# A change to a kernel

A Trainium2 kernel in raw Bass. Each change is traced through the code before it is run; then its result is given, and at the end why.

## The inputs

From the reference program:

~~~python
D_MODEL = 1024
BATCH = 1
SEQ = 512
DEPTH = 1
N_META = 16
RWKV_HEAD_DIM = 64
RWKV_HEADS = D_MODEL // RWKV_HEAD_DIM
RWKV_WIDTH = RWKV_HEADS * RWKV_HEAD_DIM
DECAY_LORA = 64
AAA_LORA = 64
GATE_LORA = 160
RWKV_LN_EPS = 64e-5
DIFF_HEAD_DIM = 64
DIFF_HEADS = D_MODEL // (2 * DIFF_HEAD_DIM)
DIFF_V_DIM = 2 * DIFF_HEAD_DIM
DIFF_QK_WIDTH = 2 * DIFF_HEADS * DIFF_HEAD_DIM
DIFF_V_WIDTH = DIFF_HEADS * DIFF_V_DIM
ROPE_THETA = 500000.0
ROPE_DIM = DIFF_HEAD_DIM // 4
D_FF = 4 * D_MODEL
N_BRANCH = 2
Q_BLOCK = 128
NORM_EPS = 1e-5
SUBLN_EPS = 1e-5
RWKV_COLS = 3 * RWKV_WIDTH + DECAY_LORA + AAA_LORA + GATE_LORA
DIFF_COLS = 2 * DIFF_QK_WIDTH + DIFF_V_WIDTH
GATE_COLS = N_BRANCH * D_MODEL
N_IN = RWKV_COLS + DIFF_COLS + GATE_COLS
_first_inputs = first_inputs
_narrow_inputs = first_inputs
CHUNK = 64
GDN_HEADS = 4
GDN_DK = 128
GDN_DV = 128
CONV_W = 4
GLA_HEADS = 4
GLA_DK = 64
GLA_DV = 128
GLA_RANK = 16
GLA_NORMALIZER = 16.0
HGRN_HEADS = 4
HGRN_EXPAND = 128
def setup_inputs(seed=0):
    out = dict(first_inputs(seed))
    for name, value in second_inputs(seed + 1).items():
        if name != "x":
            out[name + "_2"] = value
    for name, value in third_inputs(seed + 2).items():
        if name != "x":
            out[name + "_3"] = value
    return out
def setup_inputs(seed=0):
    import zlib
    import numpy as np
    out = dict(_drawn_inputs(seed))
    spreads = {}
    factors = {'gdn_dt_bias_2': 5.397,
     'norm_gain_3': 8.0,
     'b_forget_3': 8.0,
     'fox_qk_gain_3': 8.0,
     'moba_qk_gain_3': 8.0,
     'swa_qk_gain_3': 8.0,
     'sinks_3': 64.0,
     'rel_bias_3': 8.0}
    for name, (base, spread) in spreads.items():
        noise = np.random.default_rng([zlib.crc32(name.encode()), seed]).standard_normal(out[name].shape)
        drawn = base * np.exp(spread * noise) if base else spread * noise
        out[name] = __import__('jax').numpy.asarray(drawn.astype(out[name].dtype))
    for name, factor in factors.items():
        out[name] = (out[name] * factor).astype(out[name].dtype)
    return out
~~~

## The kernel

This version passes the check below. Parts that the changes do not touch are left out, as marked.

~~~python
import math
import numpy as np
import concourse.bass as bass
from concourse import mybir
F32 = mybir.dt.float32
F32R = mybir.dt.float32r
BF16 = mybir.dt.bfloat16
ALU = mybir.AluOpType
ACT = mybir.ActivationFunctionType
AXX = mybir.AxisListType.X
MUL, ADD, SUB, MAX, MIN = ALU.mult, ALU.add, ALU.subtract, ALU.max, ALU.min
RING = 5
# ... lines 13 to 18 left out
LATE = ("u1", "u2", "u4", "u8", "u16", "u32", "u64", "l1", "pl1", "pu1", "pu2", "pu4", "pu8", "pu16", "pid",
        "rst128", "sel16", "oh")
def constants():
    i = np.arange(128)
    c = {}
    c["ident"] = np.eye(128)
# ... lines 25 to 31 left out
        same = (i[:, None] // (2 * l)) == (i[None, :] // (2 * l))
# ... lines 33 to 35 left out
    for n in ("l1", "u1", "u2", "u4", "u8", "u16", "id"):
        full = np.eye(128, dtype=np.float32) if n == "id" else c[n]
        pk = np.concatenate([full[32 * b:32 * b + 32, 32 * b:32 * b + 32] for b in range(4)], 0)
# ... lines 39 to 41 left out
    pos = np.arange(T1, dtype=np.float32)
    inv = np.float32(500000.0) ** (-np.arange(0, 16, 2, dtype=np.float32) / np.float32(16))
    ang = pos[:, None] * inv.astype(np.float32)[None, :]
    cos, sin = np.ones((128, T1)), np.zeros((128, T1))
    rot = np.zeros((128, 128))
# ... lines 47 to 53 left out
    m = np.ones((128, T1)); m[:, ::CH] = 0
    c["rst88"] = m
    m = np.ones((128, T2)); m[:, ::128] = 0
    c["rst128"] = m
# ... lines 58 to 63 stand in the diff
    large = np.minimum(16 + (lr * np.float32(16)).astype(np.int32), 31)
    bk = np.where(d < 16, d, large)
    oh = np.zeros((128, 512 + 128))
    oh[bk[511 - d], d] = 1.0
    c["oh"] = oh[:, :512]
    return {k: v.astype(np.float32) for k, v in c.items()}
# ... lines 70 to 76 left out
def pack_params(I):
    P = {}
    def vec(name, a):
        a = np.asarray(a, np.float32).reshape(-1)
        P[name] = a.reshape(-1, 128).T
    def rows(name, a):
        a = np.asarray(a, np.float32)
        z = np.zeros((128, a.shape[1]), np.float32)
        z[:a.shape[0]] = a
        P[name] = z
    def rep(name, a):
        P[name] = np.broadcast_to(np.asarray(a, np.float32).reshape(1, -1), (128, np.asarray(a).size))
    P["w2a2"] = np.concatenate([np.asarray(I["rwkv_w2"])[0], np.asarray(I["rwkv_a2"])[0]], 0)
    g2 = np.asarray(I["rwkv_g2"])[0]
    P["g2a"] = g2[:128]
    rows("g2b", g2[128:])
    vec("nmix", I["norm_mix_w"])
    mu = np.asarray(I["rwkv_mu"], np.float32).reshape(-1)
    vec("mu", mu[:3072])
    vec("muwa", mu[3072:3200])
    vec("mug", np.concatenate([mu[3200:3360], np.zeros(96, np.float32)]))
# ... lines 98 to 106 left out
    conv = np.asarray(I["gdn_conv_2"])[0]
    P["conv"] = conv.reshape(4, 12, 128).transpose(2, 1, 0).reshape(128, 48)
# ... lines 109 to 112 left out
    rows("glaw2", np.asarray(I["gla_w2_2"])[0])
    vec("glab2", I["gla_b2_2"])
    vec("lb", I["hgrn_lb_logits_2"])
# ... lines 116 to 122 stand in the diff
    rep("sinks", I["sinks_3"])
    rows("relb", I["rel_bias_3"])
    return {k: np.ascontiguousarray(v, np.float32) for k, v in P.items()}
def tiles(w):
    k, n = w.shape
    w = w.reshape(k // 128, 128, n // 128, 128).transpose(2, 1, 0, 3)
    return [t.reshape(128, -1) for t in w]
def pack_weights(I):
    A = lambda n: np.asarray(I[n], np.float32).reshape(np.asarray(I[n]).shape[-2:]) if np.asarray(I[n]).ndim == 3 else np.asarray(I[n], np.float32)
    out = []
    w = A("w_in")
    pad = np.concatenate([w[:, 3072:3360], np.zeros((1024, 96), np.float32)], 1)
# ... lines 135 to 150 left out
    at = {}
# ... lines 152 to 154 left out
        at[n] = w[:, off:off + s]
        off += s
    small = np.concatenate([at["lr"], np.zeros((1024, 16), np.float32), at["be"], at["dt"], np.zeros((1024, 88), np.float32)], 1)
# ... lines 158 to 172 left out
    wg, wu, wd = [np.asarray(I[n])[0] for n in ("w_gate_2", "w_up_2", "w_down_2")]
    for group in range(4):
        experts = range(4 * group, 4 * group + 4)
        for e in experts:
            both_w = np.concatenate([wg[e], wu[e]], 1)
            out += [np.concatenate([both_w[256 * q:256 * q + 128], both_w[256 * q + 128:256 * q + 256]], 1) for q in range(4)]
        for e in experts:
            out += [wd[e, 0:128], wd[e, 128:256]]
    w = A("w_in_3")
    at, off = {}, 0
    for n, s in zip("fq fk fv ff fg mq mk mv mg sq sk sv sg wq wk wv wg".split(),
# ... lines 184 to 190 stand in the diff
        for p in range(2):
            out += [a[g + "q"][p], a[g + "k"][p], a[g + "v"][p], a[g + "g"][p]]
    for p in range(2):
        out += [a["sq"][p], a["sk"][p], a["sv"][p], a["sg"][p]]
    out += [a["wv"][0]]
    for p in range(2):
        kp = at["wk"][:, 64 * p:64 * p + 64]
        out += [a["wq"][p], tiles(np.concatenate([kp, kp], 1))[0], a["wg"][p]]
# ... lines 199 to 203 left out
def slots():
    group = np.arange(4)
    line = np.concatenate([np.arange(256), np.tile(128 * group - 1, 4), np.tile(384 - 128 * group, 4)])
    row0 = (np.arange(128) * NSLABS + N1 + 89).reshape(128, 1) * np.ones((1, 4))
    return np.concatenate([np.broadcast_to(line, (128, 288)), row0], 1)
def layout(inputs):
    I = {k: np.asarray(v) for k, v in inputs.items()}
    x = np.concatenate([I["meta_tokens"], I["x"][0]], 0)
    xT = x.T.reshape(8, 128, T1).transpose(1, 0, 2).reshape(128, 8 * T1)
# ... lines 213 to 229 left out
    def at(self, *event):
        sem, n = self.known[event] if self.known else ("con", 1)
        return self.sem(sem), n
# ... lines 233 to 240 left out
    def wait_ge(self, sem, n):
        if self.seen.get(sem.num, 0) < n:
            self.settle()
            self.seen[sem.num] = n
            self.eng.wait_ge(sem, n)
# ... lines 246 to 254 left out
    def apart(self):
        self.alone = True
        return self
# ... lines 258 to 317 left out
class Scalar(Engine):
    table = None
# ... lines 320 to 325 left out
    def act(self, out, a, f, *event, bias=0.0, scale=1.0, accum=None):
        self.tables(f)
        self.own(self.ready().activation(out, a, f, bias=bias, scale=scale, accum_out=accum), event)
    def inv_root(self, out, a, *event, bias, scale=1.0):
        self.apart().act(out, a, ACT.Ln, bias=bias, scale=scale)
# ... lines 331 to 333 left out
class Vector(Engine):
    def tt(self, out, a, b, op, *event):
        self.own(self.ready().tensor_tensor(out, a, b, op), event)
    def ts(self, out, a, s1, s2, op0, op1, *event):
        if op1 is None:
            self.own(self.ready().tensor_scalar(out, a, s1, None, op0), event)
        else:
            self.own(self.ready().tensor_scalar(out, a, s1, s2, op0, op1), event)
    def stt(self, out, a, s, b, op0, op1, *event):
        self.own(self.ready().scalar_tensor_tensor(out=out, in0=a, scalar=s, in1=b, op0=op0, op1=op1), event)
    def cp(self, out, a, *event):
        self.own(self.ready().tensor_copy(out, a), event)
    def ms(self, out, v, *event):
        self.own(self.ready().memset(out, v), event)
    def rec(self, out, a, *event):
        self.own(self.ready().reciprocal(out, a), event)
    def red(self, out, a, op, *event, neg=False):
        self.own(self.ready().tensor_reduce(out, a, AXX, op, negate=neg), event)
    def scan(self, out, d0, d1, *event):
        self.own(self.ready().tensor_tensor_scan(out, d0, d1, 0.0, MUL, ADD), event)
# ... lines 354 to 357 left out
class Tensor(Engine):
    def __init__(self, nc, eng, book, ps, ring, ident):
        super().__init__(nc, eng, book, "pe")
        self.ps, self.ring, self.ident = ps, ring, ident
# ... lines 362 to 382 left out
    def mm(self, out, l, r, start=True, stop=True, skip=False):
        self.last_ins = self.eng.matmul(out, l, r, start=start, stop=stop, skip_group_check=skip)
# ... lines 385 to 393 left out
    def colsum(self, event, emptied, ones, srcs, T, of=()):
# ... lines 395 to 402 left out
    def mm3(self, outs, wh, wl, xh, xl, first, last):
        hw = xh.shape[1] // len(outs)
        for i, (a, x) in enumerate(((wh, xh), (wh, xl), (wl, xh))):
            for j, o in enumerate(outs):
                self.mm(o, a, x[:, j * hw:(j + 1) * hw], first and i == 0, last and i == 2)
def view(ps, b, n, T, m0=0, m1=128):
# ... lines 409 to 413 left out
class Memory:
    def __init__(self, nc, arena, ring, at):
        self.nc, self.arena, self.top, self.at, self.made = nc, arena, 0, at, {}
# ... lines 417 to 423 left out
    def rounded(self, ap, width):
        name, c0, n = ap.tensor.name, ap.offset, ap.shape[1]
        out = []
        for c in range(c0, c0 + n, width):
            if (name, c, width) not in self.made:
                self.made[name, c, width] = self.nc.alloc_sbuf_tensor_at(
                    f"{name}_{c}_{width}", [128, width], F32R, offset=self.at[name] + 4 * c)
            out.append(self.made[name, c, width])
        return out
# ... lines 433 to 439 left out
    def __init__(self, K, name, offs, hi, behind=None):
        self.name, self.offs, self.behind = name, offs, behind
        self.highs, self.lows, self.after, self.then = 0, 0, [], None
# ... lines 443 to 464 left out
    A = K.A
# ... lines 466 to 475 left out
    V = K.V
# ... lines 477 to 481 left out
HALF = SLAB // 2
def pe_half(K, run, off):
    P, i = K.P, len(run.offs)
# ... lines 485 to 525 left out
    P = K.P
# ... lines 527 to 532 left out
    P, T, todo = K.P, xh[0].shape[1], []
# ... lines 534 to 542 left out
    P, T = K.P, src.shape[1]
    P.wait_ge(*K.book.at(*of))
    P.mm(K.ps[:, 512 * b:512 * b + T], K.c["ones"], src, k == 0, k == 7)
def pe_lin3(K, run, i, emptied, xh, xl, of=(), nk=8, x0=0):
    P, T = K.P, xh[0].shape[1]
# ... lines 548 to 556 left out
def pe_lin(K, off, done, emptied, x, T, m=128, of=()):
    P = K.P
# ... lines 559 to 568 left out
def out_of(K, n, T, *emptied, m0=0, m1=128):
    return view(K.ps, K.book.get(("bank",) + emptied, 0), n, T, m0, m1)
def bank_of(K, *emptied):
    return K.book.get(("bank",) + emptied, 0)
def act_squares(K, name, x, sq, T, of=()):
    A = K.A
# ... lines 575 to 578 left out
def pe_sum8(K, name, sq, T, of=None):
# ... lines 580 to 582 left out
    A, n = K.A, 2 if T > 512 else 1
# ... lines 584 to 586 left out
def dve_rms(K, name, x, wcol, out, T, rs, o0=0):
    V = K.V
# ... lines 589 to 591 left out
def pe_lnorm(K, name, x, sq, T, of=()):
    P = K.P
# ... lines 594 to 596 left out
    V, n = K.V, 1
# ... lines 598 to 606 left out
    V = K.V
# ... lines 608 to 615 left out
    V = K.V
# ... lines 617 to 627 left out
    M, T, m = K.mem, T1, Bag()
    m.base = M.top
    m.hh, m.h = M(8 * T), M(8 * T)
    m.hh_r, m.h_r = M.rounded(m.hh, T), M.rounded(m.h, T)
    m.wr = Run(K, "heads", [], [])
    m.mark = M.top
    m.hres, m.sq, m.rs = M(8 * T), M(8 * T), M(T)
    late, M.limit = M.limit, M.arena.shape[1]
    M.top = m.mark
# ... lines 637 to 642 left out
    m.at, m.bt = m.pads[0][:, 0:T], m.pads[1][:, 0:T]
# ... lines 644 to 654 left out
    d.q, d.k, d.t1, d.t2, d.V, d.O = M(T), M(T), M(T), M(T), M(5 * 128), M(T)
    d.P = [M(T) for _ in range(4)]
    d.aw = [M(512) for _ in range(2)]
    d.am, d.sc = M(256), M(64)
# ... lines 659 to 670 left out
    M.limit = late
    M.top = m.mark
    m.hx_r, m.lx_r = [[q[:, META:T] for q in x] for x in (m.hh_r, m.h_r)]
    T = T2
    m.orw, m.od, m.oyh, m.oy, m.odh = [M(8 * T) for _ in range(5)]
    M.top = (max(M.top, unit) + 7) // 8 * 8
# ... lines 677 to 683 left out
    M.top = m.mark + 8 * T
# ... lines 685 to 694 left out
    M.top = m.base + 8 * 512
# ... lines 696 to 706 left out
def blk(K, b, ci, rows=slice(0, CH), w=CH):
    o = 512 * (b + ci // 3) + (ci % 3) * w
    return K.ps[rows, o:o + w]
def part(K, b, ci, k, n, w=32):
    return K.ps[k:k + n, 512 * b + w * ci:512 * b + w * ci + w]
def pe_rwkv(K, m):
    P, at, ps, p, c, T = K.P, K.book.at, K.ps, K.p, K.c, T1
    for i, rows in enumerate((128, 128, 32)):
# ... lines 715 to 741 left out
        for n, (R, done, emptied) in enumerate(((slice(0, 64), "rw_w", "rw_e"), (slice(64, 128), "rw_a", "rw_as"))):
# ... lines 743 to 768 left out
    def parked():
        for k in range(3, PARKED):
            for g in range(2):
                b = P.bank(1, "parked", g, k)
                P.keep(b)
                for half in range(2):
                    wh, wl, done = pe_half(K, m.wr, (59 + 3 * k + g) * SLAB + half * HALF)
                    for kk in range(4):
                        kx = 4 * half + kk
# ... lines 778 to 959 left out
    P.place = None
    def gate(g, k):
        b = P.bank(1, "gate", g, k)
        P.keep(b)
        for half in range(2):
            wh, wl, done = pe_half(K, m.wr, (59 + 3 * k + g) * SLAB + half * HALF)
            for kk in range(4):
                kx = 4 * half + kk
# ... lines 968 to 983 left out
def act_rwkv(K, m, gk):
    A, at, ps, p, T = K.A, K.book.at, K.ps, K.p, T1
# ... lines 986 to 990 left out
    for i, rows in enumerate((128, 128, 32)):
# ... lines 992 to 1019 left out
        A.apart().act(m.e, m.cum, ACT.Exp, scale=EH)
# ... lines 1021 to 1024 left out
    def parked():
        A.wait_ge(*at("rw_khat", 7))
        for n in range(2 * (PARKED - 3)):
# ... lines 1028 to 1035 left out
            here = m.park[n % len(m.park)]
            A.apart().copy(here, out_of(K, 1, T2, "parked", g, k), "parked", g, k)
            A.ready().dma_start(gk[:, T2 * n:T2 * n + T2], here).then_inc(*K.book.up("gate_out", ("gate_out", n), by=16))
# ... lines 1039 to 1122 left out
    A.place = None
# ... lines 1124 to 1136 left out
    V, at, ps, p, c, T = K.V, K.book.at, K.ps, K.p, K.c, T1
# ... lines 1138 to 1152 left out
    for i, (mu, rows) in enumerate(((p["muwa"][:, 0:1], 128), (p["mug"][:, 0:1], 128), (p["mug"][:, 1:2], 32))):
# ... lines 1154 to 1302 left out
    V.place = None
# ... lines 1304 to 1316 left out
    P, at, ps, c, T, d = K.P, K.book.at, K.ps, K.c, T1, m.df
# ... lines 1318 to 1333 left out
        W = q0 + qw
# ... lines 1335 to 1381 left out
    for hd in range(8):
# ... lines 1383 to 1408 left out
def act_diff(K, m):
    A, at, ps, c, T, d = K.A, K.book.at, K.ps, K.c, T1, m.df
    def scores(hd, i):
        q0, qw = TK[i]
        W = q0 + qw
        nb = 2 if W > 512 else 1
        for sub in range(2):
            m0 = 512 * bank_of(K, "df_exp", hd, i, sub) + (496 if nb == 2 else 0)
            sc = d.sc[0:qw, 6 * i + 3 * sub:6 * i + 3 * sub + 3]
# ... lines 1418 to 1437 left out
    for hd in range(8):
# ... lines 1439 to 1470 left out
def dve_diff(K, m):
    V, at, ps, c, p, T, d, lam = K.V, K.book.at, K.ps, K.c, K.p, T1, m.df, m.lam
    def scores(hd, i):
        q0, qw = TK[i]
        W = q0 + qw
        nb = 2 if W > 512 else 1
        sc = [d.sc[0:qw, 6 * i + 3 * sub:6 * i + 3 * sub + 3] for sub in range(2)]
        Pt = [d.P[2 * (i % 2) + sub][0:qw, 0:W] for sub in range(2)]
# ... lines 1479 to 1500 left out
    for hd in range(8):
# ... lines 1502 to 1526 left out
    G, at, T = K.G, K.book.at, T1
# ... lines 1528 to 1569 left out
    A, at, T = K.A, K.book.at, T2
# ... lines 1571 to 1598 left out
    A, xs, T = K.A, m.orw[:, k * T2:k * T2 + T2], T2
# ... lines 1600 to 1603 left out
    V, at, T = K.V, K.book.at, T2
# ... lines 1605 to 1646 left out
    V = K.V
# ... lines 1648 to 1650 left out
    G, at, T = K.G, K.book.at, T2
# ... lines 1652 to 1665 left out
def pe_mlp(K, m):
    P, at, T = K.P, K.book.at, T2
    i = 0
    for half in range(2):
# ... lines 1670 to 1674 left out
        for k in range(8):
            b = P.bank(1, "h3", half, k)
            outs = [K.ps[:, 512 * b:512 * b + T]]
            for g in range(2):
                wh, wl = pe_weights(K, m.wm, i)
                for kk in range(8):
                    kx = 8 * g + kk
                    P.wait_ge(*at("H_split", half, kx))
# ... lines 1683 to 1701 left out
    A, at, T = K.A, K.book.at, T2
# ... lines 1703 to 1724 left out
    A, S = K.A, slice(k * T2, k * T2 + T2)
# ... lines 1726 to 1731 left out
    A, xs = K.A, m.orw[:, k * T2:k * T2 + T2]
# ... lines 1733 to 1736 left out
    V, at, T, p = K.V, K.book.at, T2, K.p
# ... lines 1738 to 1761 left out
    V, S = K.V, slice(k * T2, k * T2 + T2)
# ... lines 1763 to 1778 left out
    V, T = K.V, T1
# ... lines 1780 to 1795 left out
    M, T, m = K.mem, T2, Bag()
    m.x, m.start = x, M.top
    m.h, m.O, m.rs = M(8 * T), M(12 * T), M(T)
# ... lines 1799 to 1804 left out
    U.q, U.k, U.v, U.g, U.er, U.D, U.DT, U.A, U.AT, U.XT = [M(T) for _ in range(10)]
    U.M, U.VB, U.KB, U.KS, U.qi, U.u, U.wT, U.n0, U.n1 = [M(T) for _ in range(9)]
# ... lines 1807 to 1810 left out
    W = Bag()
    W.q, W.k, W.cum, W.E, W.Q, W.Kz, W.ks, W.la = [x[:, i * T:i * T + T] for i in range(8)]
    W.t0, W.t1, W.n0, W.n1, W.n2 = [M(T) for _ in range(5)]
    m.W = W
    m.V, m.Gt, m.acc = [M(T) for _ in range(2)], [M(T) for _ in range(2)], [M(T) for _ in range(2)]
    m.Sg, m.el = [M(128) for _ in range(2)], M(8)
    m.L = {n: M(4) for n in ("m", "e", "r", "lb", "om", "llb", "l1")}
    M.top = (M.top + 7) // 8 * 8
    m.spare, m.sg = M.top, m.rs
    m.hh = [M(T) for _ in range(6)] + [K.c["rst88"][:, 0:T], K.c["oh"]]
    m.hh_r = [M.rounded(q, T)[0] for q in m.hh]
# ... lines 1822 to 1824 left out
    M.top = mark
    m.Oh, m.bg = M(12 * T), M(24 * T)
    assert M.top <= m.spare
    m.h_r, m.O_r, m.Oh_r, m.y_r = [M.rounded(q, T) for q in (m.h, m.O, m.Oh, x)]
    m.wb = Run(K, "branches", [(w0 + 46 * SLAB + k * (SLAB + 512), 512) for k in range(24)] + run_of(w0 + 81 * SLAB, 8),
               wh)
    M.top = mark
# ... lines 1832 to 1843 left out
    m.R = {n: M(64) for n in ("sc", "sel", "gs", "tmp", "f", "kp", "w", "cnt")}
# ... lines 1845 to 1852 left out
    M.top = m.start
# ... lines 1854 to 1872 left out
J4 = [slice(128 * j, 128 * j + 128) for j in range(4)]
# ... lines 1874 to 1887 left out
def pe_mixers(K, m):
    P, at, ps, c, p, T, U, W = K.P, K.book.at, K.ps, K.c, K.p, T2, m.U, m.W
    w0 = N1 * SLAB
    s16 = c["sel16"].rearrange("p (e j) -> p e j", e=16)
    def bk(b):
        return ps[:, 512 * b:512 * b + 512]
    def glin(off, done, emptied):
        b = P.bank(1, *emptied)
        P.keep(b)
        for half in range(2):
            wh, wl, over = pe_half(K, m.wx, off + half * HALF)
            for k in range(4):
                kx = 4 * half + k
# ... lines 1901 to 1922 left out
        for I in I4:
# ... lines 1924 to 1928 left out
    for half in range(2):
        wh, wl, over = pe_half(K, m.wx, w0 + half * HALF)
        qh, ql, q_over = pe_half(K, m.wx, w0 + SLAB + half * HALF)
        for k in range(4):
            kx = 4 * half + k
            P.wait_ge(*at("normed", "ln0", kx))
# ... lines 1935 to 1946 left out
        P.last_ins = P.eng.transpose(bk(b)[:, 24:32], m.LR[32:40, J4[3]], c["ident"][32:40, 32:40])
# ... lines 1948 to 1960 left out
        for hd in range(4):
# ... lines 1962 to 2154 left out
    def gates():
        for i in range(24):
            b = P.bank(1, "b_gate", i)
            P.keep(b)
            for half in range(2):
                wh, wl, over = pe_half(K, m.wx, w0 + 45 * SLAB + i * (SLAB + 512) + half * HALF)
                for k in range(4):
                    kx = 4 * half + k
# ... lines 2163 to 2172 left out
    A, at, ps, c, p, T, U, W, G = K.A, K.book.at, K.ps, K.c, K.p, T2, m.U, m.W, m.G
    def bk(*emptied):
        b = bank_of(K, *emptied)
        return ps[:, 512 * b:512 * b + 512]
# ... lines 2177 to 2211 left out
        for hd in range(4):
# ... lines 2213 to 2337 left out
        A.act(x, x, ACT.Exp, scale=-1.0)
# ... lines 2339 to 2403 left out
    V, at, ps, c, p, T, U, W, G = K.V, K.book.at, K.ps, K.c, K.p, T2, m.U, m.W, m.G
    def bk(*emptied):
        b = bank_of(K, *emptied)
        return ps[:, 512 * b:512 * b + 512]
# ... lines 2408 to 2442 left out
        for hd in range(4):
# ... lines 2444 to 2656 left out
    G, at, W = K.G, K.book.at, m.W
# ... lines 2658 to 2675 left out
GATE_PART = (0, 1, 2, 2, 3, 3, 3, 3)
# ... lines 2677 to 2692 left out
    A, at, T = K.A, K.book.at, T2
# ... lines 2694 to 2708 left out
    V, at, T = K.V, K.book.at, T2
# ... lines 2710 to 2747 left out
def pool_branches(K, m, bg):
    G, at, T = K.G, K.book.at, T2
# ... lines 2750 to 2753 left out
    for n in range(4):
        k0, k1 = GATE_PART.index(n), 8 - GATE_PART[::-1].index(n)
# ... lines 2756 to 2761 left out
def pe_experts(K, m):
    P, at, ps, c, T = K.P, K.book.at, K.ps, K.c, T2
    def bk(b):
        return ps[:, 512 * b:512 * b + 512]
# ... lines 2766 to 2804 left out
    def rows(b):
        P.wait_ge(*at("r_w4"))
        o, S = P.bank(1, "e_rows", b), slice(128 * (b % 2), 128 * (b % 2) + 128)
        for n, w in enumerate((m.w4h, m.w4l)):
            for j in range(4):
                P.mm(bk(o)[:, 0:4], m.hot_r[j][:, S], w[:, 4 * j:4 * j + 4], n == 0 and j == 0, n == 1 and j == 3)
        P.did("e_rowed", b)
# ... lines 2812 to 2876 left out
    A, at, T = K.A, K.book.at, T2
# ... lines 2878 to 2932 left out
    V, at, T, R, p = K.V, K.book.at, T2, m.R, K.p
# ... lines 2934 to 3002 left out
    V, at, R, p = K.V, K.book.at, m.R, K.p
# ... lines 3004 to 3025 left out
def dve_slots(K, m, pos):
    V, at, R, p = K.V, K.book.at, m.R, K.p
# ... lines 3028 to 3031 left out
    for j in range(1, 4):
        before, here, all_ = cu[:, 12 + 4 * j:16 + 4 * j], cu[:, 4 * j:4 * j + 4], cu[:, 16 + 4 * j:20 + 4 * j]
# ... lines 3034 to 3044 left out
    V.apart().stt(o3, upto[:, 0:4].unsqueeze(1).to_broadcast([128, 4, 4]), 128.0, m.slots["over"].rearrange("p (j g) -> p j g", g=4), MUL, ADD)
# ... lines 3046 to 3049 left out
    V.red(pos, over.rearrange("p (j g) -> p j g", g=4), ADD)
def dve_shares(K, m):
    V, at, R, p = K.V, K.book.at, m.R, K.p
    cu, pos, row = R["cnt"][:, 0:32], R["cnt"][:, 48:52], R["cnt"][:, 52:55]
    upto, which = R["gs"][:, 21:24], R["gs"][:, 32:44]
    for j in range(3):
        V.apart().ts(which[:, 4 * j:4 * j + 3], upto, j + 0.5, None, ALU.is_lt, None)
        V.red(row[:, j:j + 1], which[:, 4 * j:4 * j + 3], ADD)
        V.stt(row[:, j:j + 1], row[:, j:j + 1], 24.0, m.slots["row"], MUL, ADD)
    V.cp(m.place[:, 0:7], R["cnt"][:, 48:55], "r_place")
# ... lines 3060 to 3070 left out
    V.tt(R["w"], R["kp"], R["sc"], MUL)
    w3 = R["w"].rearrange("p (j e) -> p j e", e=16)
    V.red(R["tmp"][:, 24:28], w3, ADD)
    V.rec(R["tmp"][:, 28:32], R["tmp"][:, 24:28])
    V.tt(w3, w3, R["tmp"][:, 28:32].unsqueeze(2).to_broadcast([128, 4, 16]), MUL)
# ... lines 3076 to 3081 left out
def pool_experts(K, m, table, wall, slots, yd):
    G, at = K.G, K.book.at
    G.wait_ge(*at("end", "dve", "branches"))
    G.ready().dma_start(m.slot, slots).then_inc(*K.book.up("r_slots", ("r_slots",), by=16))
    table()
    G.wait_ge(*at("r_place"))
    by_row = wall.rearrange("p (s c) -> (p s) c", c=SLAB)
    before = emptied_by(K, K.P.slabs)
# ... lines 3090 to 3107 left out
def act_block2(K, m, bg, yd):
    K.A.wait_ge(*K.book.at("end", "dve", "block1"))
    A, at, T = K.A, K.book.at, T2
    act_squares(K, "ln0", m.x, m.O, T, [("centred", "ln0", k) for k in range(8)])
    A.apart().wait_ge(*at("spread"))
    A.apart().inv_root(m.rs, m.rs, "root", "ln0", bias=0.0)
    for k in range(8):
        A.wait_ge(*at("ln0_g", k))
        A.act(m.hh_r[k][:], m.x[:, k * T:k * T + T], ACT.Identity, "ln0_hi", k, bias=K.p["ln0_b"][:, k:k + 1])
# ... lines 3117 to 3119 left out
def dve_block2(K, m):
    K.V.wait_ge(*K.book.at("con_late"))
    V, at, T = K.V, K.book.at, T2
# ... lines 3123 to 3125 left out
    V.apart().stt(m.rs, out_of(K, 1, T, "root", "ln0"), 1.0 / 1024, m.floor, MUL, ADD, "spread")
    V.wait_ge(*at("root", "ln0"))
    for k in range(9):
        if k < 8:
            xs = m.x[:, k * T:k * T + T]
            V.apart().stt(xs, xs, K.p["ln0_g"][:, k:k + 1], m.rs, MUL, MUL, "ln0_g", k)
        if k:
            V.wait_ge(*at("ln0_hi", k - 1))
            V.stt(m.h_r[k - 1][:], m.x[:, (k - 1) * T:k * T], K.p["ln0_b"][:, k - 1:k], m.hh_r[k - 1][:], ADD, SUB, "normed", "ln0", k - 1)
    dve_mixers(K, m)
    dve_branches(K, m)
    dve_experts(K, m)
def pool_block2(K, m, bg, table, wall, slots, yd):
# ... lines 3139 to 3144 stand in the diff
    m.x, m.start = x, M.top
    m.h, m.y, m.rs, m.small = M(8 * T), M(8 * T), M(T), M(32)
    m.C4, m.Cn, m.Z4 = M(T), M(T), [M(T) for _ in range(3)]
    m.table = [M(512 if i < 4 else 256) for i in range(8)]
# ... lines 3149 to 3151 left out
        o += 640 if i < 4 else 384
    for _ in range(2):
        d = Bag()
        d.q, d.k, d.V, d.g, d.s0, d.s1, d.P0, d.P1, d.t0, d.t1, d.t2, d.t3 = [M(T) for _ in range(12)]
# ... lines 3156 to 3162 stand in the diff
    m.hh_r, m.yh_r = [M.rounded(q, T)[0] for q in m.hh], [M.rounded(q, T)[0] for q in m.Lk + m.Zk]
    m.wz = Run(K, "fx", [], [])
    m.gain = {n: m.small[:, i:i + 1] for i, n in enumerate(("fox", "moba", "swa"))}
    M.top = m.start
# ... lines 3167 to 3171 left out
def keys_of(kind, i):
    k0 = max(0, i - 1) if kind == "swa" else 0
    return k0, 128 * (i + 1 - k0)
# ... lines 3175 to 3188 left out
def pe_tables(K):
    P = K.P
    P.wait_ge(*K.book.at("con_oh"))
    for i in range(8):
        b = P.bank(1, "tb_v", i)
        P.mm(K.ps[:, 512 * b:512 * b + 512], K.p["relb"][0:32, i:i + 1].to_broadcast([32, 128]), K.c["oh"][0:32])
# ... lines 3195 to 3200 left out
def dve_no_tables(K, m):
    for i in range(8):
        K.V.apart().ms(m.vec[i][:, 512:640] if i < 4 else m.vec[i], -1e30, *(("tb_none",) if i == 7 else ()))
def dve_tables(K, m):
    for i in range(0, 8, 2):
        K.V.wait_ge(*K.book.at("tb_mm", i))
        K.V.cp(*of_table(K, m, i), "tb_v", i)
def of_table(K, m, i):
    v, b = m.vec[i], out_of(K, 1, 512, "tb_v", i)
    return (v[:, 0:512], b) if i < 4 else (v[:, 128:256], b[:, 384:512])
# ... lines 3211 to 3217 stand in the diff
        b = P.bank(1, *emptied)
        P.keep(b)
        for half in range(2):
            wh, wl, over = pe_half(K, m.wz, off + half * HALF)
            for k in range(4):
                kx = 4 * half + k
                P.mm3([bk(b)], wh(k), wl(k), m.hh_r[kx], m.h_r[kx], kx == 0, kx == 7)
# ... lines 3225 to 3231 left out
    def turned(t):
        P.wait_ge(*at("fx_vt", t))
        b = P.bank(1, "fx_v", t)
        for J in J4:
# ... lines 3236 to 3247 left out
    def softmax_pair(t):
        kind, (d, V, vcol), hd = KIND[t], of_tile(m, t), 2 * (t % 2)
        bo = P.bank(1, "fx_y", t)
        P.keep(bo)
        def scores(i):
            k0, W = keys_of(kind, i)
# ... lines 3254 to 3272 stand in the diff
            for r in range(2):
                P.wait_ge(*at("fx_p", t, r, i))
                b = P.bank(1, "fx_a", t, r, i)
                for j in range(W // 128):
                    P.tr(bk(b)[:, J4[j]], d.P[2 * (i % 2) + r][:, J4[j]])
                P.did("fx_tr", t, r, i)
# ... lines 3279 to 3282 left out
            for j in range(W // 128):
                for r, R in enumerate(R2):
                    v0 = 128 * (k0 + j) + vcol[r]
                    P.mm(bk(bo)[R, J4[i]], V[:, v0:v0 + 64], d.t[2 * (i % 2) + r][:, J4[j]], j == 0, j == W // 128 - 1)
# ... lines 3287 to 3307 left out
    def sticks(t, off):
# ... lines 3309 to 3317 left out
        for r in range(2):
            R = slice(64 * r, 64 * r + 64)
            for j in range(4):
# ... lines 3321 to 3323 left out
                P.mm(bk(b)[:, 0:W], d.k[R, J4[j]], d.q[R, 128 * j:512])
                P.did("st_s", t, r, j)
                yield
            for j in range(4):
# ... lines 3328 to 3330 left out
                P.mm(bk(b)[:, 0:W], c["slo"], m.Lk[j][:, 0:W])
                for j2 in range(j + 1, 4):
                    o = 128 * (j2 - j)
                    P.mm(bk(b)[:, o:W], c["ones"], m.Lk[j2][:, 0:W - o], False, True, skip=True)
# ... lines 3335 to 3359 left out
    b, bf, bq = P.bank(1, "root", "n3"), P.bank(1, "fx_forget"), P.bank(1, "fx_q", 0)
    for half in range(2):
        fh, fl, f_over = pe_half(K, m.wz, w0 + half * HALF)
        qh, ql, q_over = pe_half(K, m.wz, w0 + SLAB + half * HALF)
        for k in range(4):
            kx = 4 * half + k
            pe_add(K, b, m.y[:, kx * T:kx * T + T], kx, "sq", "n3", kx)
# ... lines 3367 to 3373 stand in the diff
            P.mm3([bk(bq)], qh(k), ql(k), m.hh_r[kx], m.h_r[kx], kx == 0, kx == 7)
        P.did(*q_over)
        P.also("fx_proj", 0, "q")
    in_turn(dense(), local())
    for k in range(8):
        b = P.bank(1, "out_sum", k)
        for half in range(2):
            wh, wl, over = pe_half(K, m.wz, w0 + (32 + k) * SLAB + half * HALF)
            for kk in range(4):
                t = 4 * half + kk
                P.wait_ge(*at("fx_ysplit", t))
                P.mm3([bk(b)], wh(kk), wl(kk), m.yh_r[t], m.y_r[t], t == 0, t == 7)
            P.did(*over)
        P.also("out_lin", k)
def act_block3(K, m):
    A, at, ps, c, p, T = K.A, K.book.at, K.ps, K.c, K.p, T2
    def bk(*emptied):
        b = bank_of(K, *emptied)
        return ps[:, 512 * b:512 * b + 512]
    def qk_tile(t, n, gain):
# ... lines 3394 to 3397 left out
        if gain:
# ... lines 3399 to 3401 left out
            A.tables(ACT.Ln)
            A.apart().wait_ge(*at("fx_sum", t, n))
            A.apart().inv_root(d.s1 if n == "q" else d.P1, bk("fx_root", t, n), "fx_root", t, n, scale=1.0 / 64, bias=c["eps6"])
# ... lines 3405 to 3410 left out
    def gate_tile(t):
# ... lines 3412 to 3419 left out
        A.tables(ACT.Exp)
    def softmax_pair(t):
        kind, d, hd = KIND[t], of_tile(m, t)[0], 2 * (t % 2)
        def scores(i):
            W = keys_of(kind, i)[1]
# ... lines 3425 to 3431 stand in the diff
            W = keys_of(kind, i)[1]
            for r in range(2):
                A.apart().wait_ge(*at("fx_tr", t, r, i))
                A.apart().copy(d.t[2 * (i % 2) + r][:, 0:W], bk("fx_a", t, r, i)[:, 0:W], "fx_a", t, r, i)
# ... lines 3436 to 3454 left out
    def sticks(t):
# ... lines 3456 to 3463 left out
        for r in range(2):
            for j in range(4):
                W = 512 - 128 * j
                z, s0 = m.Zk[j][:, 0:W], (d.P0 if j % 2 else d.s0)[:, 0:W]
# ... lines 3468 to 3470 left out
                elif r:
                    A.apart().wait_ge(*at("st_w", t, 0, 3))
                else:
                    A.apart().wait_ge(*at("fx_cum"))
                A.apart().copy(z, bk("st_z", t, r, j)[:, 0:W], "st_z", t, r, j)
                A.act(s0, z, ACT.Abs)
                A.act(s0, s0, ACT.Exp, scale=-1.0)
                A.act(s0, s0, ACT.Ln, "st_ln", t, r, j, bias=c["one"])
                yield
            for j in range(4):
                W = 512 - 128 * j
                A.apart().wait_ge(*at("st_a", t, r, j))
                A.apart().act(d.t[j % 2][:, 0:W], d.P[j % 2][:, 0:W], ACT.Exp, "st_e", t, r, j)
# ... lines 3484 to 3499 left out
    for k in range(8):
        xs = m.x[:, k * T:k * T + T]
        A.wait_ge(*at("normed", "ln2", k))
# ... lines 3503 to 3514 stand in the diff
    s16 = c["sel16"].rearrange("p (e j) -> p e j", e=16)
    def bk(*emptied):
        b = bank_of(K, *emptied)
        return ps[:, 512 * b:512 * b + 512]
    def qk_tile(t, n, gain):
# ... lines 3520 to 3524 left out
        V.apart().stt(x, bk("fx_" + n, t), 0.125 if n == "q" and not gain else 1.0, m.rs, MUL, MUL, "fx_" + n, t)
# ... lines 3526 to 3530 left out
    def v_tile(t):
# ... lines 3532 to 3534 left out
        V.apart().tt(of_tile(m, t)[0].g, bk("fx_vt", t), m.rs, MUL, "fx_vt", t)
    def gate_tile(t):
# ... lines 3537 to 3541 left out
        V.apart().tt(of_tile(m, t)[0].g, bk("fx_g", t), m.rs, MUL, "fx_g", t)
    def softmax_pair(t):
        kind, d, hd = KIND[t], of_tile(m, t)[0], 2 * (t % 2)
        for i in range(4):
# ... lines 3546 to 3557 stand in the diff
                if kind == "swa":
# ... lines 3559 to 3565 stand in the diff
                yield
        yield
        finish(t, ("fx_o", t, 3), d)
# ... lines 3569 to 3590 left out
    def sticks(t):
# ... lines 3592 to 3597 left out
        for r in range(2):
            for j in range(4):
                W = 512 - 128 * j
                s0, s1 = (d.s0, d.s1) if j % 2 == 0 else (d.P0, d.P1)
                s0, s1, z, lk = s0[:, 0:W], s1[:, 0:W], m.Zk[j][:, 0:W], m.Lk[j][:, 0:W]
                V.apart().wait_ge(*at("st_ln", t, r, j))
                V.apart().stt(s1, z, 0.0, s0, MAX, ADD)
                V.tt(z, z, s1, SUB)
                if r:
                    V.apart().wait_ge(*at("st_o", t, 0, 3))
                V.apart().ts(lk, s1, -1.0, None, MUL, None)
                V.tt(lk[:, 0:128], lk[:, 0:128], c["sup"], MUL, "st_lk", t, r, j)
                yield
            for j in range(4):
# ... lines 3612 to 3614 left out
                V.apart().tt(d.P[j % 2][:, 0:W], m.Zk[j][:, 0:W], bk("st_a", t, r, j)[:, 0:W], ADD, "st_a", t, r, j)
# ... lines 3616 to 3627 left out
            yield
            yield from gate_tile(t)
            yield
            yield from softmax_pair(t)
# ... lines 3632 to 3641 stand in the diff
            V.apart().wait_ge(*at("e_zt", k))
            V.apart().ts(m.x[:, k * T:k * T + T], bk("normed", "ln2", k), p["ln2_g"][:, k:k + 1], p["ln2_b"][:, k:k + 1], MUL, ADD, "normed", "ln2", k)
        if k:
            V.wait_ge(*at("fx_hi", k - 1))
# ... lines 3646 to 3655 stand in the diff
    for k in range(8):
        xs = m.x[:, k * T:k * T + T]
        V.apart().wait_ge(*at("out_lin", k))
        V.apart().tt(xs, xs, out_of(K, 1, T, "out_sum", k), ADD, "out_sum", k)
def pool_block3(K, m, skew):
# ... lines 3661 to 3667 left out
    for i in range(8):
        W, n, table = m.vec[i].shape[1], m.table[i].shape[1], "table%d" % i
# ... lines 3670 to 3672 left out
        G.ready().dma_start(m.table[i][:, 0:n], line).then_inc(*K.book.up(table, (table, i), by=16))
    while m.wz.lows < len(m.wz.offs):
        pool_half(K, m.wz)
def layout_engines(nc, book, xT, out, con, par, wall, slots, at, blocks=(1, 2, 3)):
# ... lines 3677 to 3687 left out
    K.ring_r = K.mem.rounded(ring[:, :], SLAB)
    half = K.mem.rounded(ring[:, :], HALF)
# ... lines 3690 to 3698 left out
    assert at["con"]["oh"][0] + 512 == at["ncon"] and at["con"]["sel16"][0] + 2560 == at["ncon"]
# ... lines 3700 to 3705 left out
    small = (("eps5", 1e-5), ("eps6", 1e-6), ("epsgn", 64e-5), ("one", 1.0), ("tiny", 1e-37))
    for i, (k, v) in enumerate(small):
        K.c[k] = eps[:, i:i + 1]
    m1 = memory1(K)
    m2 = memory2(K, m1.out)
    m2.floor = m1.floor
    K.m2 = m2
    K.raw += m2.soon + m2.late
    K.ring_r += [K.mem.rounded(q, SLAB)[0] for q in m2.soon + m2.late]
    K.mem.limit += at["con"]["sel16"][0] - early
    m3 = m2.third = memory3(K, m1.out)
    od = nc.dram_tensor("od", [128, 8 * T2], F32, kind="Internal").ap()
    oy = nc.dram_tensor("oy", [128, 8 * T2], F32, kind="Internal").ap()
    yd = nc.dram_tensor("yd", [896, 1024], F32, kind="Internal").ap()
    bg = nc.dram_tensor("bg", [128, 24 * T2], F32, kind="Internal").ap()
    gk = nc.dram_tensor("gk", [128, (2 * PARKED - 6) * T2], F32, kind="Internal").ap()
    skew = [nc.dram_tensor(f"skew{i}", [128 * 640], F32, kind="Internal").ap() for i in range(8)]
    with nc.Block() as block:
        @block.tensor
        def _(eng):
            K.P = Tensor(nc, eng, book, psum, ring, K.c["ident"])
            K.P.wait_ge(*book.at("con"))
            K.P.wait_ge(*book.at("eps"))
            if 1 in blocks:
                pe_block1(K, m1)
# ... lines 3731 to 3735 left out
        def _(eng):
            K.A = Scalar(nc, eng, book, "act")
            K.A.wait_ge(*book.at("eps"))
            if 1 in blocks:
                act_block1(K, m1, gk)
# ... lines 3741 to 3745 left out
        def _(eng):
            K.V = Vector(nc, eng, book, "dve")
            for i, (k, v) in enumerate(small):
                K.V.apart().ms(K.c[k], v, *(("eps",) if i == len(small) - 1 else ()))
            K.V.wait_ge(*book.at("con"))
            K.V.wait_ge(*book.at("par"))
            if 1 in blocks:
                dve_block1(K, m1)
# ... lines 3754 to 3758 left out
        def _(eng):
# ... lines 3760 to 3763 left out
            def table():
# ... lines 3765 to 3775 left out
        def _(eng):
# ... lines 3777 to 3780 left out
            eng.dma_start(m1.hres, xT).then_inc(*book.up("x_in", ("x_in",), by=16))
# ... lines 3782 to 3784 left out
            for n, (off, size, done) in enumerate(slabs):
# ... lines 3786 to 3799 left out
                if slabs[n][2] == ("slab", "gates", HRES + 1):
                    sp.wait_ge(*book.at("merged", 7))
                    eng.dma_start(m1.orw.rearrange("p (k t) -> p k t", t=T2), xT.rearrange("p (k t) -> p k t", t=T1)[:, :, META:T1]).then_inc(*book.up("x_again", ("x_again",), by=16))
            sp.wait_ge(*book.at("out_sum", 7))
            eng.dma_start(out, m1.out).then_inc(*book.up("stored", ("stored",), by=16))
# ... lines 3805 to 3842 left out
~~~

## The check

Each version is built for the chip and then run in the instruction-level simulator with its race detector on. The run must end, and the outputs must be finite and agree with the reference within bounds. A version can fail by a data race, a semaphore race, a deadlock, NaN or inf, wrong values, a read of memory that it has not written, or a refusal by the build. The simulator fills memory that was never written with NaN and refuses most reads of bytes that still belong to an earlier tile.

## Change 1, to the kernel above

~~~diff
--- before.py
+++ after.py
@@ -58,6 +58,8 @@
     s = np.zeros((128, 16, 128))
     for e in range(16):
         s[e, e] = 1.0
+    for e in range(4):
+        s[32 + e, e] = 1.0
     c["sel16"] = s.reshape(128, 2048)
     d = np.arange(0, 512)
     lr = (np.log(np.maximum(d, 1).astype(np.float32) / np.float32(16)) / np.float32(math.log(1024 / 16))).astype(np.float32)
@@ -116,7 +118,8 @@
     P["wr"] = np.asarray(I["w_router_2"]).reshape(8, 128, 16).transpose(1, 0, 2).reshape(128, 128)
     rep("rb", I["router_bias_2"])
     vec("ng3", I["norm_gain_3"])
-    rows("bf", np.asarray(I["b_forget_3"]).reshape(4, 1))
+    bf = np.asarray(I["b_forget_3"]).reshape(4, 1)
+    rows("bf", np.concatenate([bf, np.zeros((28, 1), np.float32), bf], 0))
     for n in ("fox", "moba", "swa"):
         g = np.asarray(I[n + "_qk_gain_3"])[0]
         P[n + "g"] = np.concatenate([g, g], 1).T
@@ -184,7 +187,7 @@
                     (256, 256, 256, 4, 256, 256, 256, 256, 256, 256, 256, 256, 256, 256, 128, 128, 256)):
         at[n] = w[:, off:off + s]
         off += s
-    at["ff"] = np.concatenate([at["ff"], np.zeros((1024, 124), np.float32)], 1)
+    at["ff"] = np.concatenate([at["ff"], np.zeros((1024, 28), np.float32), at["ff"], np.zeros((1024, 92), np.float32)], 1)
     a = {n: tiles(v) for n, v in at.items()}
     out += a["ff"]
     for g in "fm":
@@ -3139,6 +3142,7 @@
     pool_mixers(K, m)
     pool_branches(K, m, bg)
     pool_experts(K, m, table, wall, slots, yd)
+FORGET = 36
 KIND = ("fox", "fox", "moba", "moba", "stick", "stick", "swa", "swa")
 def memory3(K, x):
     M, T, m = K.mem, T2, Bag()
@@ -3156,7 +3160,8 @@
         d.sc, d.P, d.t = M(64), (d.P0, d.P1, d.s0, d.s1), (d.t0, d.t1, d.t2, d.t3)
         m.d.append(d)
     m.vt, m.seln, m.Lk = M(T), M(512), [M(T) for _ in range(4)]
-    m.Zk, m.one4 = m.Z4 + [m.C4], m.Lk[0]
+    m.Zk, m.one4 = m.Z4 + [m.Cn], m.Lk[0]
+    m.cum_r, m.seln_r = M.rounded(m.C4, T)[0], M.rounded(m.seln, 512)[0]
     M.top = (M.top + 7) // 8 * 8
     m.hh = [M(T) for _ in range(6)] + [K.c["rst88"][:, 0:T], K.p["w2a2"][:, 0:T]]
     m.h_r, m.y_r = M.rounded(m.h, T), M.rounded(m.y, T)
@@ -3211,7 +3216,6 @@
 def pe_block3(K, m):
     P, at, ps, c, T = K.P, K.book.at, K.ps, K.c, T2
     w0 = (N1 + 185) * SLAB
-    s16 = c["sel16"].rearrange("p (e j) -> p e j", e=16)
     def bk(b):
         return ps[:, 512 * b:512 * b + 512]
     def glin(off, done, emptied):
@@ -3254,19 +3258,13 @@
             P.wait_ge(*at("fx_qk", t, "k"))
             s_ = [bk(P.bank(1, "fx_e", t, r, i))[:, 0:W] for r in range(2)]
             for r, R in enumerate(R2):
-                P.mm(s_[r], d.q[R, J4[i]], d.k[R, 128 * k0:128 * (i + 1)], True, False)
+                P.mm(s_[r], d.q[R, J4[i]], d.k[R, 128 * k0:128 * (i + 1)], True, kind != "fox")
             if kind == "fox":
                 P.wait_ge(*at("fx_cum"))
                 P.wait_ge(*at("fx_seln"))
                 for r in range(2):
-                    P.mm(s_[r], m.Cn[0:4, J4[i]], s16[0:4, hd + r, 0:1].to_broadcast([4, W]), False, False)
-                    P.mm(s_[r], m.seln[0:4, J4[hd + r]], m.Cn[0:4, 0:W], False, True)
+                    P.mm(s_[r], m.seln_r[0:FORGET, J4[hd + r]], m.cum_r[0:FORGET, 0:W], False, True)
                     P.mm(s_[r][:, W - 128:W], c["ident16"][:], c["negm16"][:], False, True, skip=True)
-            else:
-                for r in range(2):
-                    n, wide = (hd + r, 512) if kind == "moba" else (4 + hd + r, 256)
-                    P.wait_ge(*at("table%d" % n, n))
-                    P.mm(s_[r], c["ident"], m.table[n][:, wide - W:wide], False, True)
             P.did("fx_s", t, i)
         def values(i):
             k0, W = keys_of(kind, i)
@@ -3367,7 +3365,7 @@
             if kx == 7:
                 P.did("sum", "n3")
             P.wait_ge(*at("fx_low", kx))
-            P.mm3([bk(bf)[0:4]], fh(k)[:, 0:4], fl(k)[:, 0:4], m.hh_r[kx], m.h_r[kx], kx == 0, kx == 7)
+            P.mm3([bk(bf)[0:FORGET]], fh(k)[:, 0:FORGET], fl(k)[:, 0:FORGET], m.hh_r[kx], m.h_r[kx], kx == 0, kx == 7)
             if k == 3:
                 P.did(*f_over)
                 P.also("fx_flin")
@@ -3425,7 +3423,11 @@
             for r in range(2):
                 sc = d.sc[:, 32 * r + 8 * i:32 * r + 8 * i + 8]
                 A.apart().wait_ge(*at("fx_max", t, r, i))
-                A.apart().act(d.P[2 * (i % 2) + r][:, 0:W], bk("fx_e", t, r, i)[:, 0:W], ACT.Exp, "fx_e", t, r, i, bias=sc[:, 0:1], accum=sc[:, 1:2])
+                Pt = d.P[2 * (i % 2) + r][:, 0:W]
+                if kind == "fox":
+                    A.apart().act(Pt, bk("fx_e", t, r, i)[:, 0:W], ACT.Exp, "fx_e", t, r, i, bias=sc[:, 0:1], accum=sc[:, 1:2])
+                else:
+                    A.apart().act(Pt, Pt, ACT.Exp, "fx_x", t, r, i, bias=sc[:, 0:1], accum=sc[:, 1:2])
                 if kind == "swa":
                     A.apart().act(sc[:, 4:5], p["sinks"][:, hd + r:hd + r + 1], ACT.Exp, "fx_sink", t, r, i, bias=sc[:, 0:1])
         def values(i):
@@ -3503,12 +3505,12 @@
         A.copy(m.hh_r[k][:], xs, "fx_hi", k, scale=p["ng3"][:, k:k + 1])
         A.apart().act(m.y[:, k * T:k * T + T], xs, ACT.Square, "sq", "n3", k)
     act_root(K, "n3", m.rs, T, 1.0 / 1024, c["eps6"])
-    v, a = m.Z4[0][0:4], m.Z4[1][0:4]
+    v, a = m.Z4[0][0:FORGET], m.Z4[1][0:FORGET]
     A.apart().wait_ge(*at("fx_forget"))
-    A.apart().act(v, v, ACT.Identity, bias=p["bf"][0:4, 0:1])
+    A.apart().act(v, v, ACT.Identity, bias=p["bf"][0:FORGET, 0:1])
     A.act(a, v, ACT.Abs)
     A.act(a, a, ACT.Exp, scale=-1.0)
-    A.act(a, a, ACT.Ln, "fx_fln", bias=c["one"][0:4])
+    A.act(a, a, ACT.Ln, "fx_fln", bias=c["one"][0:FORGET])
     in_turn(dense(), local())
 def dve_block3(K, m):
     V, at, ps, c, p, T = K.V, K.book.at, K.ps, K.c, K.p, T2
@@ -3546,12 +3548,22 @@
             W, sc = keys_of(kind, i)[1], [d.sc[:, 32 * r + 8 * i:32 * r + 8 * i + 8] for r in range(2)]
             V.wait_ge(*at("fx_s", t, i))
             for r in range(2):
-                s_ = bk("fx_e", t, r, i)[:, 0:W]
-                if kind == "swa":
-                    V.apart().red(sc[r][:, 3:4], s_, MAX)
+                s_, Pt = bk("fx_e", t, r, i)[:, 0:W], d.P[2 * (i % 2) + r][:, 0:W]
+                if kind == "fox":
+                    V.apart().red(sc[r][:, 0:1], s_, MAX, "fx_max", t, r, i, neg=True)
+                    continue
+                n, wide = (hd + r, 512) if kind == "moba" else (4 + hd + r, 256)
+                V.apart().wait_ge(*at("table%d" % n, n))
+                if i > 1:
+                    V.apart().wait_ge(*at("fx_tr", t, r, i - 2))
+                V.apart().tt(Pt, s_, m.table[n][:, wide - W:wide], ADD, "fx_e", t, r, i)
+            for r in range(2):
+                Pt = d.P[2 * (i % 2) + r][:, 0:W]
+                if kind == "moba":
+                    V.red(sc[r][:, 0:1], Pt, MAX, "fx_max", t, r, i, neg=True)
+                elif kind == "swa":
+                    V.red(sc[r][:, 3:4], Pt, MAX)
                     V.ts(sc[r][:, 0:1], sc[r][:, 3:4], p["sinks"][:, hd + r:hd + r + 1], -1.0, MAX, MUL, "fx_max", t, r, i)
-                else:
-                    V.apart().red(sc[r][:, 0:1], s_, MAX, "fx_max", t, r, i, neg=True)
             yield
             for r in range(2):
                 Pt = d.P[2 * (i % 2) + r][:, 0:W]
@@ -3559,7 +3571,7 @@
                     V.apart().wait_ge(*at("fx_sink", t, r, i))
                     V.apart().tt(sc[r][:, 1:2], sc[r][:, 1:2], sc[r][:, 4:5], ADD)
                 else:
-                    V.wait_ge(*at("fx_e", t, r, i))
+                    V.wait_ge(*at("fx_e" if kind == "fox" else "fx_x", t, r, i))
                 V.rec(sc[r][:, 2:3], sc[r][:, 1:2])
                 V.ts(Pt, Pt, sc[r][:, 2:3], None, MUL, None, "fx_p", t, r, i)
             if i:
@@ -3632,10 +3644,12 @@
     def forget():
         yield
         V.apart().wait_ge(*at("fx_fln"))
-        V.apart().stt(m.C4[0:4], m.Z4[0][0:4], 0.0, m.Z4[1][0:4], MIN, SUB)
-        V.scan(m.Cn[0:4], m.one4[0:4], m.C4[0:4], "fx_cum")
+        V.apart().stt(m.C4[0:FORGET], m.Z4[0][0:FORGET], 0.0, m.Z4[1][0:FORGET], MIN, SUB)
+        V.scan(m.Cn[0:FORGET], m.one4[0:FORGET], m.C4[0:FORGET])
+        V.cp(m.cum_r[0:FORGET], m.Cn[0:FORGET])
+        V.tt(m.cum_r[32:FORGET], m.Cn[32:FORGET], m.cum_r[32:FORGET], SUB, "fx_cum")
         for e in range(4):
-            V.apart().ts(m.seln[0:4, J4[e]], s16[0:4, e, :], -1.0, None, MUL, None, *(("fx_seln",) if e == 3 else ()))
+            V.apart().ts(m.seln_r[0:FORGET, J4[e]], s16[0:FORGET, e, :], -1.0, None, MUL, None, *(("fx_seln",) if e == 3 else ()))
     ready = []
     for k in range(9):
         if k < 8:
@@ -3646,10 +3660,10 @@
             V.stt(m.h_r[k - 1][:], m.x[:, (k - 1) * T:k * T], p["ng3"][:, k - 1:k], m.hh_r[k - 1][:], MUL, SUB, "fx_low", k - 1)
     for n in ("fox", "moba", "swa"):
         V.apart().ts(m.gain[n], p[n + "g"][:, 0:1], 0.125, None, MUL, None)
-    V.apart().ms(m.one4[0:4], 1.0)
+    V.apart().ms(m.one4[0:FORGET], 1.0)
     V.apart().wait_ge(*at("root", "n3"))
     V.apart().wait_ge(*at("fx_flin"))
-    V.apart().tt(m.Z4[0][0:4], out_of(K, 1, T, "fx_forget", m1=4), m.rs[0:4], MUL, "fx_forget")
+    V.apart().tt(m.Z4[0][0:FORGET], out_of(K, 1, T, "fx_forget", m1=FORGET), m.rs[0:FORGET], MUL, "fx_forget")
     for i in range(8):
         V.wait_ge(*at("skewed%d" % i, i))
     in_turn(dense(), local(), forget(), splits())
~~~

### Trace

1. Hunks in order.
   - `sel16` gains ones at `[32+e, e]`, e=0..3.
   - `bf` becomes 36 rows (4, 28 zeros, 4).
   - `ff` columns become 4+28+4+92 = 128.
   - `FORGET = 36`.
   - `Zk[3]` becomes `Cn` instead of `C4`; `cum_r` and `seln_r` alias `C4` and `seln`.
   - `s16` is dropped from PE.
   - The fox score matmuls drop the query term and use the aliases; moba and swa lose the table matmul.
   - The forget projection has M=36.
   - ACT does Exp in place for moba/swa with new event `fx_x`; ACT forget rows become 36.
   - Vector adds the tables into `d.P`, waits `fx_tr` for i>1, and posts `fx_e`.
   - `forget()` makes hi/lo rows; the memset and scaling cover 36 rows.

2. Does the 36-row projection hold together? Weight columns 0..3 and 32..35 carry the same four columns, and 4..31 are zero. `P.mm3([bk(bf)[0:FORGET]], fh(k)[:, 0:FORGET], ...)` writes PSUM partitions 0..35 of one bank, starting at 0. Vector reads `out_of(..., m1=FORGET)` into `Z4[0][0:36]`. ACT adds `p["bf"][0:FORGET, 0:1]`, whose rows 32..35 repeat `bf` and whose rows 4..31 are 0. Rows 4..31 therefore give about -0.693 per step, and about -355 after 512 steps: finite. Rows 32..35 duplicate rows 0..3. `one4[0:FORGET]` is set to 1.0 before the scan. Every row that is read has a writer.

3. Is hi/lo made in the right order? `stt` writes `C4[0:36]`; `scan` reads it into `Cn`; `cp` writes `cum_r` (the bytes of `C4`) from `Cn`; `tt` replaces rows 32..35 by `Cn - cum_r`. The Trainium skill warns that two Vector instructions in a row do not make a read-after-write safe without a wait. Only the first is `apart()`; scan, cp and tt use the unmarked form, as does `V.ts(Pt, ...)` after `V.rec`, which has the same kind of dependency. The body of `ready()` is left out, but `apart` sets `alone`, which marks the exceptions. Both `tt` inputs start at partition 32, one quadrant. All 36 rows of `cum_r` are last written through the F32R name, as an F32R matmul operand would want. `fx_cum` is on the `tt`, the last writer.

4. Are the selector rows right? For e=0..3, `s16[0:36, e, :]` is one on rows e and 32+e and zero elsewhere; rows 4..15 hold their ones at other e. `seln_r` is thus -1 on two rows, so the K=36 product is -(hi + lo) of the key's cumulative sum. The zero rows meet finite data. -1 is exact in F32R, and the residual row restores what rounding hi loses.

5. The dropped `m.Cn[0:4, J4[i]]` term is one constant per query row. Softmax is unchanged by it, and `neg=True` on `V.red(... MAX ...)` takes the maximum of the same shifted row. Scores grow by the size of the cumulative sum; at hundreds or a thousand an fp32 ulp is around 6e-5, small. The causal mask still acts on differences inside one 128-key block as before. No fault follows.

6. Accumulation flags: fox has start=True, stop=False, then stop=True, then the skipped-check mask matmul on the last 128 columns, as before. For other kinds `kind != "fox"` gives start and stop on the single matmul. The groups are closed.

7. Buffer swap. `cum_r` (`C4`) must live through fox scores; `Cn` is free after `fx_cum`. Sticks write `Zk[3]`, now `Cn`, after `A.apart().wait_ge(*at("fx_cum"))`, and the `yh_r` list also names `Cn` rather than `C4`. Neither touches `C4`. If `Zk` had kept `C4`, sticks would overwrite `cum_r`; the edited line closes that. The aliases add no bytes.

8. moba/swa at t=2, i=0: Vector waits `fx_s`, then the table DMA event, then `tt(Pt, s_, table[n][:, 512-128:512])`, with one PSUM input and one SBUF input: legal. At i=3, W=512 and the slice is 0:512. swa has W=128 or 256 in a 256 slice. The removed PE wait on the table has its replacement on Vector, now the reader. `fx_e` comes from that `tt`, the only remaining reader of the bank, so PE may reuse it. The red that follows is unmarked and sees `Pt`.

9. Could `Pt` be overwritten early? `d.P` is (P0, P1, s0, s1). At i=2 `Pt` is P0/P1, last read by the i=0 transposes; `fx_tr(t, r, 0)` is waited. At i=3, `fx_tr(t, r, 1)`. At i=0 and 1 the earlier users are the norm scratch of this tile and the previous tile of the bag. ACT's `inv_root` into `s1`/`P1` follows PE's `fx_sum`, and Vector consumes the roots to make q and k before `fx_qk`. Where the previous tile is a softmax tile, it ends with Vector's `finish(t, ("fx_o", t, 3), d)`, after the last transposes.

10. Could ACT's `gate_tile` use P0 or P1 as scratch, when Vector now writes them rather than ACT? Its body is left out; the printed Vector half writes `.g`. For i=1 Vector has already waited `fx_x(t, r, 0)` or `fx_sink`, both later on ACT's queue. Only i=0 remains unseen, and nothing printed shows a conflict.

11. ACT waits `fx_max`, does Exp in place, and posts `fx_x`; Vector waits that for moba. For swa it waits `fx_sink`, a later ACT instruction; the Trainium skill gives ScalarE a strict FIFO queue. `sc[:, 1:2]` is the accumulator in both branches, so normalisation is unchanged.

12. Does the new `fx_tr` wait close a cycle? At i=2 Vector waits `fx_tr(t, r, 0)`. PE posts it after `fx_p(t, r, 0)`, which Vector issued in iteration 0, plus a bank for `fx_a`. ACT must itself pass `values(0)` before overwriting `P` at i=2 in the earlier form, so transposes for i=0 could not depend on scores work for i=2 there. The bank allocator is left out; printed lines show no cycle.

13. `sel16` rows 32..35 also reach block 2. Its matmul uses are left out; a 16-way selector reads rows 0..15, and no printed line there reads row 32.

14. Nothing printed fails. The riskiest new access is Vector's write of `d.P`, closed by `fx_tr` at i-2 and `finish` across tiles; next is `cum_r`, closed by moving `Zk[3]` to `Cn`. Remaining risk lies in the unseen gate scratch and bank order. The forecast is a pass.

Verdict before the run: it passes the check (chance of passing: 80 in 100).

### Result

The version failed with a data race.

~~~text
PsumBankConflict: PSUM bank conflict (core 0): PE WRITE(psum) and the earlier PE WRITE(psum) both use PSUM bank 7, partitions 0-31, and nothing orders them: the earlier instruction is PE instruction #15284 and engine PE is only synchronized with PE instructions through #15250. PSUM collision: two Tensor Engine matmuls from different row tiles (stationary operands at SBUF partitions 64 and 0, tiling mode 64x128) write the same PSUM bank quadrant (partitions 0-127 and 0-127) without ordering. The PE array runs different row tiles of one tiling mode concurrently; on trn2 this is NRT error 1004 (PSUM_COLLISION) at 4 or more fp32 columns per matmul and silently wrong sums at 1-2 columns.
Prior Instruction I-17774 :  PE Matmult out=[dt.float32@psum_set+3584:[[4096, 128], [1, 128]]] in=[dt.float32@arena_set+3102528:[[48072, 64], [1, 128]], dt.float32@arena_set+3102016:[[48072, 64], [1, 128]]] start_tensor_calc=True stop_tensor_calc=False tile_size=(64, 128) tile_position=(64, 0) 
Current Instruction I-17777 :  PE Matmult out=[dt.float32@psum_set+3584:[[4096, 128], [1, 128]]] in=[dt.float32r@arena_19776_512_216_set:[[512, 36], [1, 128]], dt.float32r@arena_38336_512_217_set+128:[[512, 36], [1, 128]]] start_tensor_calc=False stop_tensor_calc=True tile_size=(64, 128) tile_position=(0, 0) 
~~~

## Trying a fix

The earlier write, I-17774, is the query-key matmul of r=1: `d.q[R, J4[i]]` and `d.k[R, ...]` lie on partitions 64 to 127, so it runs as tile (64, 128) at (64, 0). The current one, I-17777, adds `m.seln_r[0:FORGET, J4[hd + r]]` (column offset 128, hence hd + r = 1) into the same bank 7. `FORGET = 36` rows need a 64-row tile at (0, 0): same mode, other row tile, so queue order does not separate the writes. Step 6 checked only flags. The old four-row terms did not share the 64-row mode. A repair must leave that mode and keep rows 32 to 35; 128 rows do so, as the mask matmul already does. The residual `tt` must then stay on its four rows.

~~~diff
--- before.py
+++ after.py
@@ -3143,5 +3143,5 @@
     pool_branches(K, m, bg)
     pool_experts(K, m, table, wall, slots, yd)
-FORGET = 36
+FORGET = 128
 KIND = ("fox", "fox", "moba", "moba", "stick", "stick", "swa", "swa")
 def memory3(K, x):
@@ -3648,5 +3648,5 @@
         V.scan(m.Cn[0:FORGET], m.one4[0:FORGET], m.C4[0:FORGET])
         V.cp(m.cum_r[0:FORGET], m.Cn[0:FORGET])
-        V.tt(m.cum_r[32:FORGET], m.Cn[32:FORGET], m.cum_r[32:FORGET], SUB, "fx_cum")
+        V.tt(m.cum_r[32:36], m.Cn[32:36], m.cum_r[32:36], SUB, "fx_cum")
         for e in range(4):
             V.apart().ts(m.seln_r[0:FORGET, J4[e]], s16[0:FORGET, e, :], -1.0, None, MUL, None, *(("fx_seln",) if e == 3 else ()))
~~~

The selector matmul becomes a 128-row tile, so it no longer shares a tiling mode with the 64-row score matmul; the removed table matmul with `c["ident"]` had that shape and passed. Rows 36 to 127 get zero weights, zero bias and ones from `one4`, so their sums are finite and meet zero selectors. Columns and space are unchanged. The remaining risk is a second fault hidden by the first, likely in left-out gate scratch or in the new writes of `d.P`. Chance of passing: 80 in 100.

The patched version passed the check.

The run confirms that the 128-row selector matmul no longer meets the 64-row one in one tiling mode; nothing of the change is given up, and no chip was tried. Two phrases are too strong. "A repair must leave that mode": for `r`=1, selector rows starting at partition 64 would share the score matmul's row tile. "must then stay on its four rows": the values do not demand it, as rows 36 to 63, for instance, meet zero selectors.

## Why change 1 failed

The rule is in the message and in the Trainium skill's PSUM page: different row tiles of one tiling mode may not write one bank and quadrant unordered; queue order is not enough.

Before the change the added terms had four contraction rows, likely a 32-row tile and so another mode than the 64-row score matmul.

The rule is the chip's: that page reports error 1004 at 4 or more fp32 columns per matmul.

The trace in hindsight. Step 6 fell short. What it says of the flags holds, but it checked only start and stop and ended "The groups are closed", which leaves out the order of the writes on the array. No step compared the start partitions of the stationary operands, although step 4 wrote down "the K=36 product" and the group's first matmul uses `d.q[R, ...]` with `R` at 64 for the second head.

The printed lines pointed to it, though `R2` is defined in lines left out and the message is what shows the partitions 64 and 0: `FORGET = 36` exceeds one 32-row strip, while the removed matmuls had 4 rows (`m.Cn[0:4, ...]`, `m.seln[0:4, ...]`). The patched version keeps the group and its queue order and alters the row count, whose effect on the row tile the trace left unexamined.

Step 14's "Nothing printed fails" falls with it, as does its placing of the remaining risk. Step 12 argued from what `values(0)` must do although those lines are partly left out. The sums in steps 2 and 5 hold.

To carry over. When a change alters the contraction rows or the start partition of a matmul that writes the same bank and quadrant as another matmul, work out each matmul's row tile (size and position). Writes from two different row tiles of one tiling mode into one bank and quadrant need ordering, and the TensorE queue alone does not give it.
